# A change to a kernel

A Trainium2 kernel in Tile for eight cores. Each change is traced through the code before it is run; then its result is given, and at the end why.

## The inputs

From the reference program:

~~~python
D_MODEL = 1024
BATCH = 1
SEQ = 1024
DEPTH = 1
HEAD_DIM = 64
NSA_HEADS = 8
NSA_GROUPS = 2
NSA_REP = NSA_HEADS // NSA_GROUPS
CMP_BLOCK = 32
CMP_STRIDE = 16
CMP_HIDDEN = 256
SEL_BLOCK = 64
SEL_TOPK = 16
NSA_WINDOW = 512
NSA_QBLOCK = 128
SWA_HEADS = 8
SWA_KV_HEADS = 2
SWA_REP = SWA_HEADS // SWA_KV_HEADS
SWA_WINDOW = 128
SWA_QBLOCK = 128
D_FF = 4 * D_MODEL
NUM_BUCKETS = 32
MAX_DISTANCE = 1024
N_BIAS_HEADS = NSA_HEADS + SWA_HEADS
RMS_EPS = 1e-6
NSA_Q_DIM = NSA_HEADS * HEAD_DIM
NSA_KV_DIM = NSA_GROUPS * HEAD_DIM
SWA_Q_DIM = SWA_HEADS * HEAD_DIM
SWA_KV_DIM = SWA_KV_HEADS * HEAD_DIM
IN_SIZES = (NSA_Q_DIM,) + (NSA_KV_DIM,) * 6 + (3 * NSA_HEADS, SWA_Q_DIM, SWA_KV_DIM, SWA_KV_DIM, D_MODEL, D_MODEL)
IN_DIM = int(sum(IN_SIZES))
IN_OFFSETS = tuple(int(o) for o in np.cumsum(IN_SIZES)[:-1])
kernel_name = 'hybrid_nsa_swa_sink_gated_block'
_drawn_inputs = setup_float32
def setup_float32(seed: int = 0) -> dict:
    key = jax.random.key(0)
    ks = jax.random.split(key, 20)
    nrm = lambda k, shape, scale: jax.random.normal(k, shape, jnp.float32) * scale
    gain = lambda k: 1.0 + nrm(k, (DEPTH, D_MODEL), 0.05)
    cin = CMP_BLOCK * HEAD_DIM
    return {
        'x': nrm(ks[0], (BATCH, SEQ, D_MODEL), 1.0),
        'norm_mix_pre': gain(ks[1]),
        'norm_mix_post': gain(ks[2]),
        'norm_mlp_pre': gain(ks[3]),
        'norm_mlp_post': gain(ks[4]),
        'w_in': nrm(ks[5], (DEPTH, D_MODEL, IN_DIM), D_MODEL ** -0.5),
        'cmp_pos_k': nrm(ks[6], (DEPTH, CMP_BLOCK, HEAD_DIM), 0.5),
        'cmp_w1_k': nrm(ks[7], (DEPTH, cin, CMP_HIDDEN), cin ** -0.5),
        'cmp_w2_k': nrm(ks[8], (DEPTH, CMP_HIDDEN, HEAD_DIM), CMP_HIDDEN ** -0.5),
        'cmp_pos_v': nrm(ks[9], (DEPTH, CMP_BLOCK, HEAD_DIM), 0.5),
        'cmp_w1_v': nrm(ks[10], (DEPTH, cin, CMP_HIDDEN), cin ** -0.5),
        'cmp_w2_v': nrm(ks[11], (DEPTH, CMP_HIDDEN, HEAD_DIM), CMP_HIDDEN ** -0.5),
        'attn_sinks': nrm(ks[12], (DEPTH, SWA_HEADS), 0.5),
        'rel_bias': nrm(ks[13], (NUM_BUCKETS, N_BIAS_HEADS), 0.5),
        'w_up_nsa': nrm(ks[14], (DEPTH, NSA_Q_DIM, D_MODEL), NSA_Q_DIM ** -0.5),
        'w_up_swa': nrm(ks[15], (DEPTH, SWA_Q_DIM, D_MODEL), SWA_Q_DIM ** -0.5),
        'w_out': nrm(ks[16], (DEPTH, D_MODEL, D_MODEL), D_MODEL ** -0.5),
        'w_mlp_in': nrm(ks[17], (DEPTH, D_MODEL, D_FF), D_MODEL ** -0.5),
        'w_mlp_out': nrm(ks[18], (DEPTH, D_FF, D_MODEL), D_FF ** -0.5),
    }
def setup_float32(seed=0):
    import zlib
    import numpy as np
    out = dict(_drawn_inputs(seed))
    spreads = {}
    factors = {'attn_sinks': 8.0}
    for name, (base, spread) in spreads.items():
        noise = np.random.default_rng([zlib.crc32(name.encode()), seed]).standard_normal(out[name].shape)
        drawn = base * np.exp(spread * noise) if base else spread * noise
        out[name] = jnp.asarray(drawn.astype(out[name].dtype))
    for name, factor in factors.items():
        out[name] = (out[name] * factor).astype(out[name].dtype)
    return out
def setup_inputs():
    return {k: jnp.asarray(v).astype(jnp.bfloat16) for k, v in setup_float32(0).items()}
~~~

## The kernel

This version passes the check below. Parts that the changes do not touch are left out, as marked.

~~~python
import ml_dtypes
import numpy as np
from contextlib import ExitStack
import concourse.bass as bass
from concourse import mybir
from concourse.libnrt import (
    TRN2_NUM_CORES_PER_NODE,
    PhysicalAddress,
    get_dma_mask_from_physical,
    logical_to_physical_core_id,
)
BF = mybir.dt.bfloat16
F32 = mybir.dt.float32
ACT = mybir.ActivationFunctionType
ALU = mybir.AluOpType
AX = mybir.AxisListType
GROUPS = [list(range(8))]
EPS = 1e-6
MASKED = -1e30
DEN_MIN, DEN_MAX, BIAS_MAX = 1e-12, 1e20, 40.0
ALL_IN_RANGE = 128 * 32 + 32 * 16
GUARD_ENGINES = (mybir.EngineType.PE, mybir.EngineType.Activation, mybir.EngineType.DVE)
BRANCHES = ("win", "swa", "cmp", "slc")
OFF_Q, OFF_KV, OFF_GN, OFF_QS, OFF_GA, OFF_GB = 0, 512, 1280, 1304, 2072, 3096
BUCKET_STARTS = list(range(16)) + [16, 21, 27, 35, 46, 59, 77, 99, 128, 166, 216, 280, 363, 470, 609, 790]
def input_shard_spec():
    return {
        "x": (None, ("core_a", "core_b", "hbm"), None),
        "w_up_nsa": (None, None, "hbm"),
        "w_up_swa": (None, None, "hbm"),
        "w_out": (None, "hbm", None),
        "w_mlp_in": (None, None, "hbm"),
        "w_mlp_out": (None, "hbm", None),
    }
def bucket(d):
    return int(np.searchsorted(np.asarray(BUCKET_STARTS), d, side="right") - 1)
# ... lines 37 to 53 left out
def cmp_mask():
    n = np.arange(64)[:, None]
    i = np.arange(514)[None, :]
    return ((i >= 8 * n + 16) & (n < 63)).astype(ml_dtypes.bfloat16)
def bcast(ap, n):
    return ap.unsqueeze(len(ap.shape)).to_broadcast(list(ap.shape) + [n])
def core_of_rank(arm, rank):
    logical = arm.logical - arm.logical % 8 + rank
    return logical_to_physical_core_id(logical % TRN2_NUM_CORES_PER_NODE, arm.node_id_4 & 1, trn_type="TRN2")
def kernel(tc, ins, outs):
# ... lines 64 to 66 left out
    w_in_k = ins["w_in"][0].rearrange("(k p) c -> p k c", p=128)
    pid = nc.partition_id()
    rep = pid // 2
    half = pid % 2
# ... lines 71 to 78 left out
    with es:
# ... lines 80 to 85 left out
        dp = es.enter_context(tc.tile_pool(name="dp", bufs=1, space=bass.MemoryType.DRAM))
        e1 = ExitStack()
        bank = [e1.enter_context(tc.tile_pool(name="pbank", bufs=8, space=bass.MemoryType.PSUM))]
        def bank_tile(shape, dtype, name):
            return bank[0].tile(shape, dtype, name=name, tag="bank")
        def after(d, e):
            tc.add_manual_dep(d.ins, e.ins.name, mybir.DependencyInfo(mybir.DependencyClass.Sync, mybir.DependencyReason.DATA),
                              reason="keep the DMA queues short")
        class Exchange:
            def __init__(self, outs, sems):
                self.outs = [o[:] for o in outs]
                self.cm = tc.collective(replica_groups=GROUPS, shared_outs=self.outs, sems=sems)
                self.cc = self.cm.__enter__()
                self.free = list(self.cc.sems)
            def close(self):
                self.cm.__exit__(None, None, None)
            def gather(self, dst, src):
                sem = self.free.pop(0)
                inc = self.cc.remote_dma_broadcast_einops(dst, src, remote_sem=sem, repeat="R p f -> S p R f")
                self.cc.wait_inc(sem, inc, acquire=[dst])
            def scatter(self, dst, src):
                sem = self.free.pop(0)
                inc = self.cc.remote_dma_broadcast_einops(dst, src, remote_sem=sem, rearrange="R p S f -> S p R f")
                self.cc.wait_inc(sem, inc, acquire=[dst])
            def tell_entered(self, token):
                sem = self.free.pop(0)
                told = self.cc.remote_sem_update_broadcast(sem).ins
                self.told = (sem, told.remote_sem_inc(), token)
            def wait_entered(self):
                sem, inc, token = self.told
                self.cc.wait_inc(sem, inc, acquire=[token[:]])
            def swap_with_partner(self, dst, src):
                sem = self.free.pop(0)
                engines = set()
                for arm in tc.SwitchCoreId([mybir.EngineType.Pool], n=128):
                    me, peer = arm.pa.phys, core_of_rank(arm, arm.logical % 8 ^ 1)
                    mask = get_dma_mask_from_physical(me, peer)
                    to = PhysicalAddress.from_phys(peer)
                    self.cc.remote_dma(dst, src, remote_sem=sem, pid=to.pnc, routing_id=to.rid, dma_engine_mask=mask)
                    engines.add(bin(mask).count("1"))
                assert len(engines) == 1, engines
                self.cc.wait_inc(sem, engines.pop(), acquire=[dst])
            def send_to_rank0(self, dsts, srcs):
                def mask(arm, rank):
                    return get_dma_mask_from_physical(core_of_rank(arm, rank), core_of_rank(arm, 0))
# ... lines 131 to 141 left out
        u_all = cp.tile([128, 2, 8, 128], BF, name="u_all")
        uo, up_ = u_all[:, 0], u_all[:, 1]
        kvA = al.tile([128, 8, 520], BF, name="kvA")
        kvB = al.tile([128, 8, 520], BF, name="kvB")
        qr = al.tile([128, 8, 128], BF, name="qr")
        hr = al.tile([128, 8, 70], F32, name="hr")
        hT = al.tile([128, 8, 64], BF, name="hT")
        orT = cp.tile([128, 8, 256], BF, name="orT")
        first = Exchange([up_, kvA, kvB, qr, hr, hT, orT], 7)
        xt = cp.tile([128, 1024], BF, name="xt")
# ... lines 152 to 154 left out
        ident = cp.tile([128, 128], BF, name="ident")
        g_.dma_start(out=ident[:], in_=c_ident[:, :])
        gpre = al.tile([8, 128], BF, name="gpre")
        gpre2 = al.tile([8, 128], BF, name="gpre2")
        sy.dma_start(out=gpre[:], in_=ins["norm_mix_pre"][0].rearrange("(k p) -> k p", p=128))
        oh = al.tile([33, 2, 896], BF, name="oh")
        sy.dma_start(out=oh[:], in_=c_oh[bass.ds(half, 1)].rearrange("o b h c -> b (o h) c"))
        tab = al.tile([33, 16], BF, name="tab")
        v.memset(tab[32:33], MASKED)
        g_.dma_start(out=tab[0:32], in_=ins["rel_bias"][:, :])
        wA, wB = (al.tile([128, 8, 256], BF, name=nm) for nm in ("wA", "wB"))
        wQ = al.tile([128, 8, 512], BF, name="wQ")
# ... lines 167 to 170 left out
        wgn = al.tile([128, 8, 24], BF, name="wgn")
        later.append(sy.dma_start(out=wgn[:], in_=w_in_k[:, :, OFF_GN:OFF_GN + 24]))
        w1 = al.tile([128, 2, 2, 2, 256], BF, name="w1")
        pos = al.tile([32, 2, 2, 64], BF, name="pos")
        w2 = al.tile([128, 2, 2, 64], BF, name="w2")
        misc = al.tile([128, 644], BF, name="misc")
        flip, mask = misc[:, 0:128], misc[0:64, 128:642]
        later.append(sy.dma_start(out=misc[:], in_=c_misc[:, :]))
        def w1_dmas():
            for ty, nm in enumerate(("k", "v")):
                w1d = ins["cmp_w1_" + nm][0].rearrange("(m o d) h -> d m o h", m=4, d=64)
                for g in range(2):
                    sy.dma_start(out=w1[64 * g:64 * g + 64, ty].rearrange("d a i h -> d (a i) h").unsqueeze(2), in_=w1d[:, :, bass.ds(pid, 1), :])
        sinks = al.tile([128, 8], BF, name="sinks")
        lkv = [al.tile([128, 520], BF, name=f"lkv{i}") for i in range(2)]
        for loc in lkv:
            g_.memset(loc[:, 256:520], 1.0)
        hb = al.tile([128, 8, 70], F32, name="hb")
        g_.memset(hb[:, :, 63], 0.0)
        vc = al.tile([64, 132], BF, name="vc")
        g_.memset(vc[:], 1.0)
        qz = [[al.tile([128, 4, 2, 64], BF, name=f"q{i}{g}") for g in range(2)] for i in range(2)]
# ... lines 193 to 195 left out
        epst = cp.tile([128, 2], F32, name="epst")
        v.memset(epst[:, 0:1], EPS)
        v.memset(epst[:, 1:2], 4 * EPS)
        warm = cp.tile([128, 1], F32, name="warm")
        s.activation(warm[:], epst[:, 0:1], ACT.Sqrt)
        def rstd_of(ssq, scale, name, eps):
            r = cp.tile([128, 1], F32, name=name)
            s.activation(r[:], ssq[:], ACT.Sqrt, bias=eps, scale=scale)
            ri = cp.tile([128, 1], F32, name=name + "i")
            v.reciprocal(ri[:], r[:])
            return ri
        def square_sum(src, name):
            sq = cp.tile([128, 2], F32, name=name + "2")
            s.activation(junk[:, 0:512], src[:, 0:512], ACT.Square, accum_out=sq[:, 0:1])
            v.scalar_tensor_tensor(junk[:, 512:1024], src[:, 512:1024], 1.0, src[:, 512:1024], op0=ALU.mult, op1=ALU.mult, accum_out=sq[:, 1:2])
            sm = cp.tile([128, 1], F32, name=name)
            v.tensor_tensor(sm[:], sq[:, 0:1], sq[:, 1:2], op=ALU.add)
            return sm
        def scaled_rows(dst, src, r):
            v.tensor_scalar(dst[:, 0:640], src[:, 0:640], r[:], None, op0=ALU.mult)
            s.activation(dst[:, 640:1024], src[:, 640:1024], ACT.Copy, scale=r[:])
        def transposed_scaled(src, gcol, dst, cut=5):
            tps = []
            for lo, hi in ((0, cut), (cut, 8)):
                tp = bank_tile([128, 5, 128], BF, "tp")
                for k in range(lo, hi):
                    t.transpose(tp[:, k - lo, :], src[:, k * 128:(k + 1) * 128], ident[:])
                tps.append(tp)
            d = v.tensor_tensor(dst[:, 0:cut], tps[0][:, 0:cut], bcast(gT[:, gcol:gcol + cut], 128), op=ALU.mult)
            for k in range(cut, 8):
                s.activation(dst[:, k], tps[1][:, k - cut], ACT.Copy, scale=gT[:, gcol + k:gcol + k + 1])
            return d
        zero = cp.tile([128, 512], BF, name="zero")
        v.memset(zero[:], 0.0)
        def keep_warm(n):
            for _ in range(n):
                ps = bank_tile([128, 512], F32, "idle")
                t.matmul(ps[:], zero[:, 0:128], zero[:], start=True, stop=True)
        keep_warm(11)
        junk = cp.tile([128, 1024], BF, name="junk")
        rs0 = rstd_of(square_sum(xt, "ss"), 1.0 / 1024, "rs0", epst[:, 0:1])
        gT = cp.tile([128, 16], F32, name="gT")
        etm = al.tile([33, 4], BF, name="etm")
# ... lines 239 to 248 left out
        un = cp.tile([128, 1024], BF, name="un")
# ... lines 250 to 256 left out
        for ty, nm in enumerate(("k", "v")):
            g_.dma_start(out=pos[:, ty, 0, :], in_=ins["cmp_pos_" + nm][0])
            g_.dma_start(out=w2[:, ty], in_=ins["cmp_w2_" + nm][0].rearrange("(h p) d -> p h d", p=128))
        g_.dma_start(out=sinks[:], in_=ins["attn_sinks"][0].unsqueeze(0).to_broadcast([128, 8]))
        uu = (uo, up_)
        fsb = al.tile([2, 2, 896], BF, name="fsb")
# ... lines 263 to 266 left out
        fd = dp.tile([2, 2, 896], BF, name="fd")
        sy.dma_start(out=fd[:], in_=fsb[:])
        fda = fd[:]
        hank = al.tile([128, 2, 832], BF, name="hank")
        w1_dmas()
        for hk in range(2):
            skew = bass.AP(tensor=fda.tensor, offset=fda.offset + hk * 896, ap=[[1, 64], [1792, 2], [1, 832]])
            sy.dma_start(out=hank[64 * (1 - hk):64 * (1 - hk) + 64], in_=skew)
        sel = al.tile([128, 2, 8], BF, name="sel")
        for i in range(2):
            v.tensor_copy(out=sel[:, i].unsqueeze(2), in_=ident[:].rearrange("p (m c) -> p m c", c=8)[:, bass.ds(half * 8, 8), bass.ds(rep + 4 * i, 1)])
        s.activation(warm[:], epst[:, 0:1], ACT.Exp)
        def kv_banks():
            return [bank_tile([128, 2, 128], F32, "kvp") for _ in range(2)]
        def kv_matmuls(ps, w, q):
            for k in range(8):
                t.matmul(ps[0][:, q], w[:, k, 0:128], uu[q][:, k, :], start=(k == 0 and q == 0), stop=(k == 7), skip_group_check=True)
            for k in range(8):
                t.matmul(ps[1][:, q], uu[q][:, k, :], w[:, k, 128:256], start=(k == 0 and q == 0), stop=(k == 7), skip_group_check=True)
        def kv_out(ps, i, every):
            loc = lkv[i]
            s.activation(loc[:, 0:256].rearrange("p (t c) -> p t c", t=2), ps[0][:], ACT.Copy)
            d = v.tensor_copy(out=loc[:, 256:520].rearrange("p (t c) -> p t c", t=2)[:, :, 2:130], in_=ps[1][:])
            first.gather(every[:], loc[:])
            return d
        def q_matmuls(q):
            for k4 in range(2):
                for r in range(4):
                    wr = wQ[:].rearrange("p k (g r d) -> p k g r d", g=2, r=4)[:, :, :, r, :]
                    for k in range(4 * k4, 4 * k4 + 4):
                        for g in range(2):
                            t.matmul(qp[r % 2][64 * g:64 * g + 64, r // 2, q, :], wr[:, k, g], uu[q][:, k, :],
                                     start=(k == 0 and q == 0 and r < 2), stop=(k == 7), skip_group_check=True)
        psA = kv_banks()
        kv_matmuls(psA, wA, 0)
        pos_ps = bank_tile([128, 2, 32], BF, "pos_ps")
        def positions():
            for ty in range(2):
                v.tensor_copy(out=pos[:, ty, 1], in_=pos[:, ty, 0])
                t.transpose(pos_ps[:, ty], pos[:, ty].rearrange("o g d -> o (g d)"), ident[0:32, 0:32])
            posT = al.tile([128, 2, 32], F32, name="posT")
            v.tensor_copy(out=posT[:], in_=pos_ps[:])
            posc = al.tile([128, 2, 2, 2], F32, name="posc")
            v.tensor_copy(out=posc[:].rearrange("p y a i -> p y (a i)").unsqueeze(3), in_=posT[:].rearrange("p y (m o) -> p y m o", m=4)[:, :, :, bass.ds(pid, 1)])
            return posc
        qp = [bank_tile([128, 2, 2, 128], F32, "qp") for _ in range(2)]
        q_matmuls(0)
        kv_matmuls(psA, wA, 1)
        kv_out(psA, 0, kvA)
        qsrc = al.tile([128, 4, 2, 2, 64], BF, name="qsrc")
        q_matmuls(1)
        for r in range(4):
            src = qp[r % 2][:, r // 2].rearrange("p q (h j) -> p h q j", h=2)
            if r % 2 == 0:
                v.tensor_copy(out=qsrc[:, r], in_=src)
            else:
                s.activation(qsrc[:, r], src, ACT.Copy)
        first.scatter(qr[:], qsrc[:].rearrange("p r h q j -> p (r h) (q j)"))
        posc = positions()
        psB = kv_banks()
        for q in range(2):
            kv_matmuls(psB, wB, q)
        lastB = kv_out(psB, 1, kvB)
        def key_tile(hi, kt):
            return 2 * (kt // 2) + hi, (kt % 2) ^ hi
        def k_of(kvx, hi, kt):
            r, q = key_tile(hi, kt)
            return kvx[:, r, 128 * q:128 * q + 128]
        def v_of(kvx, hi, kt, g):
            r, q = key_tile(hi, kt)
            o = 256 + 132 * q + 1 + 65 * g
            return kvx[:, r, o:o + 65]
# ... lines 339 to 342 left out
        for q in range(2):
            for k in range(8):
                t.matmul(gnp[:, q, :], wgn[:, k, :], uu[q][:, k, :], start=(k == 0 and q == 0), stop=(k == 7), skip_group_check=True)
        ebs = al.tile([128, 2, 512], BF, name="ebs")
        ebn = al.tile([128, 2, 320], BF, name="ebn")
        ebw = al.tile([128, 2, 128], BF, name="ebw")
# ... lines 349 to 356 left out
        gnt = al.tile([24, 2, 2, 64], BF, name="gnt")
        s.activation(gnt[:], gnp[:].rearrange("p q (h j) -> p h q j", h=2), ACT.Tanh, scale=0.5)
        def gates_for_heads():
            gtp = pac.tile([128, 2, 24], BF, name="gtp", tag="acc")
            for h in range(2):
                t.transpose(gtp[:, h, :], gnt[:, h].rearrange("p q j -> p (q j)"), ident[0:24, 0:24])
            for h in range(2):
                for g in range(2):
                    v.tensor_copy(out=hb[:, :, 64:70].rearrange("p (r h) (g b) -> p h g r b", h=2, g=2)[:, h, g],
                                  in_=gtp[:, h, :].rearrange("p (g r b) -> p g r b", g=2, r=4)[:, g])
        floor = al.tile([128, 4, 2, 4], F32, name="floor")
        g_.memset(floor[:], DEN_MIN)
        g_.tensor_scalar(floor[:, 2, :, 0], misc[:, 642:644][:, bass.ds(half, 1)].to_broadcast([128, 2]), -DEN_MIN, DEN_MIN, op0=ALU.mult, op1=ALU.add)
        ones = al.tile([128, 1], BF, name="ones")
        g_.memset(ones[:], 1.0)
        tok = al.tile([32, 16], BF, name="tok")
        tok2 = al.tile([32, 16], BF, name="tok2")
        tcnt = al.tile([32, 1], F32, name="tcnt")
        tcntb = al.tile([32, 1], BF, name="tcntb")
        def check_biases():
            v.tensor_scalar(tok[:], tab[0:32], BIAS_MAX, None, op0=ALU.is_le)
            v.scalar_tensor_tensor(tok2[:], tab[0:32], -BIAS_MAX, tok[:], op0=ALU.is_ge, op1=ALU.mult, accum_out=tcnt[:])
            v.tensor_copy(out=tcntb[:], in_=tcnt[:])
        dens = al.tile([128, 4, 2, 4], F32, name="dens")
        keep_warm(5)
        esink = al.tile([128, 8], F32, name="esink")
        s.activation(esink[:], sinks[:], ACT.Exp)
        qT = [[q[:].rearrange("p k q j -> p (k q j)") for q in qs] for qs in qz]
        def queries(i):
            q4 = qr[:].rearrange("p (k i) (q j) -> p k i q j", i=2, q=2)[:, :, i]
            for g in range(2):
                q = qz[i][g]
                p0 = slice(64 * g, 64 * g + 64)
                if i == 0:
                    v.tensor_copy(out=q[p0], in_=q4[p0])
                else:
                    for tl in range(2):
                        s.activation(q[p0, :, tl, :], q4[p0, :, 1 - tl, :], ACT.Copy)
        queries(0)
        xc = al.tile([128, 2, 2, 64], BF, name="xc")
        xp = al.tile([128, 2, 2, 2, 64], BF, name="xp")
        def compress_inputs():
            kca = kvA[:].rearrange("p (k i) f -> p k i f", i=2)[:, :, 0, 0:256].rearrange("p k (q m c) -> p k q m c", q=2, c=8)
            for i in range(2):
                for q in range(2):
                    v.tensor_copy(out=xc[:, 0, i].rearrange("p (k q n) -> p k q n", k=4, q=2)[:, :, q].unsqueeze(3),
                                  in_=kca[:, :, q, bass.ds(half * 8, 8), bass.ds(rep + 4 * i, 1)])
            vsel = psm.tile([128, 8, 2, 8], F32, name="vsel", tag="sm")
            for tt in range(8):
                r, q = key_tile(0, tt)
                t.matmul(vsel[:, tt].rearrange("p i n -> p (i n)"), kvA[:, r, 256 + 132 * q + 2:256 + 132 * q + 130],
                         sel[:].rearrange("p i n -> p (i n)"), start=(tt == 0), stop=True, skip_group_check=True)
            v.tensor_copy(out=xc[:, 1].rearrange("p i (t n) -> p t i n", t=8), in_=vsel[:])
            for ab in range(2):
                v.tensor_tensor(xp[:, ab].rearrange("p y i n -> p y i n")[:, :, :, 0:63], xc[:, :, :, ab:63 + ab], bcast(posc[:, :, ab], 63), op=ALU.add)
        def hidden_partials():
            hp = [psm.tile([128, 2, 2, 64], F32, name="hp", tag="sm") for g in range(2)]
            for ty in range(2):
                for ht in range(2):
                    for ab in range(2):
                        for i in range(2):
                            for g in range(2):
                                t.matmul(hp[g][:, ht, ty, 0:63], w1[64 * g:64 * g + 64, ty, ab, i, 128 * ht:128 * ht + 128],
                                         xp[64 * g:64 * g + 64, ab, ty, i, 0:63],
                                         start=(i == 0 and ht == 0 and ty == 0 and ab == 0), stop=(ab == 1 and i == 1), skip_group_check=True)
            for g in range(2):
                dst = hb[:, :, 0:63].rearrange("p (h y g) n -> p g h y n", y=2, g=2)[:, g]
                (s.copy if g else v.tensor_copy)(out=dst, in_=hp[g][:, :, :, 0:63])
            first.scatter(hr[:], hb[:])
        def hidden_gelu():
            h4 = al.tile([128, 4, 64], F32, name="h4")
            g_.tensor_tensor(h4[:], hr[:, 0:4, 0:64], hr[:, 4:8, 0:64], op=ALU.add)
            h2 = al.tile([128, 2, 64], F32, name="h2")
            g_.tensor_tensor(h2[:], h4[:, 0:2], h4[:, 2:4], op=ALU.add)
            hx = al.tile([128, 64], F32, name="hx")
            g_.tensor_tensor(hx[:], h2[:, 0], h2[:, 1], op=ALU.add)
            hq = al.tile([128, 64], F32, name="hq")
            g_.tensor_tensor(hq[:], hx[:], hx[:], op=ALU.mult)
            g_.tensor_scalar(hq[:], hq[:], 0.044715, 1.0, op0=ALU.mult, op1=ALU.add)
            g_.tensor_tensor(hq[:], hq[:], hx[:], op=ALU.mult)
            return hx, hq
        def hidden_out(hx, hq):
            ht_ = al.tile([128, 64], F32, name="ht_")
            s.activation(ht_[:], hq[:], ACT.Tanh, scale=0.7978845608028654)
            g_.tensor_scalar(ht_[:], ht_[:], 0.5, 0.5, op0=ALU.mult, op1=ALU.add)
            hg = al.tile([128, 64], BF, name="hg")
            g_.tensor_tensor(hg[:], ht_[:], hx[:], op=ALU.mult)
            first.gather(hT[:], hg[:])
        kcT = al.tile([128, 64], BF, name="kcT")
        def compressed_kv():
            kvc = pmm.tile([128, 2, 512], F32, name="kvc", tag="mm")
            for g in range(2):
                for ht in range(2):
                    t.matmul(kvc[64 * g:64 * g + 64, 0, 0:64], w2[:, 0, ht, :], hT[:, 4 * ht + g, :], start=(ht == 0), stop=(ht == 1), skip_group_check=True)
            for g in range(2):
                for ht in range(2):
                    t.matmul(kvc[0:64, 1, 64 * g:64 * g + 64], hT[:, 4 * ht + 2 + g, :], w2[:, 1, ht, :], start=(ht == 0 and g == 0), stop=(ht == 1), skip_group_check=True)
            v.tensor_copy(out=kcT[:], in_=kvc[:, 0, 0:64])
            v.tensor_copy(out=vc[:, 2:130], in_=kvc[0:64, 1, 0:128])
        bulk = []
        def load(dst, src, dep=None):
            d = sy.dma_start(out=dst, in_=src)
            for e in ([bulk[-2]] if len(bulk) >= 2 else []) + ([dep] if dep is not None else []):
                after(d, e)
            bulk.append(d)
        wG = [wp.tile([128, 8, 512], BF, name=f"wG{i}") for i in range(2)]
        for ab, o in ((1, OFF_GB), (0, OFF_GA)):
            for i in range(2):
                load(wG[ab][:, 4 * i:4 * i + 4], w_in_k[:, 4 * i:4 * i + 4, bass.ds(half * 512 + o, 512)], dep=lastB)
        wup = [None, None]
        for ab, nm in ((1, "w_up_swa"), (0, "w_up_nsa")):
            wt = wp.tile([128, 4, 512], BF, name=nm)
            wv = ins[nm][0].rearrange("(g r d) c -> g d r c", g=2, r=4)
            for g in range(2):
                load(wt[64 * g:64 * g + 64], wv[g])
            wup[ab] = wt
        wout = wp.tile([128, 4, 1024], BF, name="wout")
        wov = ins["w_out"][0].rearrange("(k p) c -> p k c", p=128)
        for i in range(2):
            load(wout[:, 2 * i:2 * i + 2], wov[:, 2 * i:2 * i + 2])
        gB = []
        for nm in ("norm_mix_post", "norm_mlp_post"):
            gb = wp.tile([128, 1024], BF, name="gB" + nm)
            load(gb[:], ins[nm][0].unsqueeze(0).to_broadcast([128, 1024]))
            gB.append(gb)
        w1v = ins["w_mlp_in"][0].rearrange("(k p) c -> p k c", p=128)
        w2v = ins["w_mlp_out"][0].rearrange("(k p) c -> p k c", p=128)
        wm1 = [wp.tile([128, 8, 512], BF, name=f"wm1_{i}") for i in range(4)]
        def load_wm1(pieces, dep=None):
            for n in pieces:
                i, k = n // 2, n % 2
                load(wm1[i][:, 4 * k:4 * k + 4], w1v[:, 4 * k:4 * k + 4, 512 * i:512 * i + 512], dep=dep)
        load_wm1(range(3))
        e1.close()
        e2 = ExitStack()
        pmm = e2.enter_context(tc.tile_pool(name="pmm", bufs=2, space=bass.MemoryType.PSUM, reuse_waits="tile"))
        pac = e2.enter_context(tc.tile_pool(name="pac", bufs=1, space=bass.MemoryType.PSUM, reuse_waits="tile"))
        psm = e2.enter_context(tc.tile_pool(name="psm", bufs=2, space=bass.MemoryType.PSUM, reuse_waits="tile"))
        gsel = al.tile([128, 3, 2, 4], F32, name="gsel")
        esel = al.tile([128, 2], F32, name="esel")
        def gate_values():
            for b in range(3):
                v.tensor_scalar(gsel[:, b], hr[:, :, 64:70].rearrange("p (k i) (g b) -> p g k i b", i=2, b=3)[:, :, :, 0, b], 0.5, 0.5, op0=ALU.mult, op1=ALU.add)
            v.tensor_copy(out=esel[:].unsqueeze(2), in_=esink[:].rearrange("p (g r) -> p g r", g=2)[:, :, bass.ds(rep, 1)])
        class Branch:
            def __init__(self, nm, gate, sink=False):
                self.nm, self.gate, self.sink = nm, gate, sink
                self.acc = None
                self.o = al.tile([128, 4, 2, 64], BF, name="o" + nm)
                self.den = dens[:, BRANCHES.index(nm)]
            def sums(self, sink_term=None):
                base = self.acc[:]
                dn = bass.AP(tensor=base.tensor, offset=base.offset, ap=[base.ap[0], [577, 2], [66, 4]])
                if self.sink:
                    v.tensor_tensor(self.den, dn, bcast(esel[:], 4) if sink_term is None else sink_term, op=ALU.add)
                else:
                    v.tensor_scalar(self.den, dn, 1e-30, None, op0=ALU.max)
            def normalize(self, cf=None):
                a4 = self.acc[:, :, 0:264].rearrange("p g (q c) -> p g q c", c=66)[:, :, :, 1:65]
                if cf is None:
                    cf = ap_.tile([128, 2, 4], F32, name="cf")[:]
                    v.reciprocal(cf, self.den)
                    if self.gate is not None:
                        v.tensor_tensor(cf, cf, gsel[:, self.gate], op=ALU.mult)
                v.tensor_tensor(self.o[:].rearrange("p q g d -> p g q d"), a4, bcast(cf, 64), op=ALU.mult)
            def finish(self):
                self.sums()
                self.normalize()
        class Step:
            rows = 128
            def __init__(self, br, kvx, hi, q, eb, bias, width, kts):
                self.br, self.kvx, self.hi, self.q, self.eb, self.bias = br, kvx, hi, q, eb, bias
                self.parts, off = [], 0
                for kt in kts:
                    j0, j1 = 64 * kt, min(512, 64 * kt + width)
                    self.parts.append((kt, j0, j1, off))
                    off += j1 - j0
                self.n = off
                self.first = kts[0] == 0
                self.last = kts[-1] == 7
            def scores(self):
                self.st = pmm.tile([128, 2, 512], F32, name="st", tag="mm")
                for kt, j0, j1, off in self.parts:
                    for g in range(2):
                        t.matmul(self.st[:, g, off:off + j1 - j0], k_of(self.kvx, self.hi, kt), self.q[g][:, j0:j1], start=True, stop=True)
            def full_scores(self, less=None):
                self.st = pmm.tile([128, 2, 512], F32, name="st", tag="mm")
# ... lines 544 to 556 left out
            def max_into(self, mx):
                for kt, j0, j1, off in self.parts:
                    w = mx[:, :, j0:j1]
                    v.tensor_tensor(w, w, self.st[:, :, off:off + j1 - j0], op=ALU.max)
            def full_exp(self):
                self.pt = ap_.tile([128, 2, 512], BF, name="pt")
                s.activation(self.pt[:, :, 0:self.n], self.st[:, :, 0:self.n], ACT.Exp, scale=0.125)
            def exp(self):
                n = self.n
                self.pt = ap_.tile([128, 2, 512], BF, name="pt")
                s.activation(self.pt[:, :, 0:n], self.st[:, :, 0:n], ACT.Exp, scale=0.125)
                for kt, j0, j1, off in self.parts:
                    w = self.pt[:, :, off:off + j1 - j0]
                    v.tensor_tensor(w, w, self.eb[:, :, 0:j1 - j0], op=ALU.mult)
            def products(self):
                if self.first:
                    self.br.acc = pac.tile([128, 2, 512], F32, name="acc", tag="acc")
                pieces = [(g, qt, kt, off - j0, max(j0, 128 * qt), min(j1, 128 * qt + 128))
                          for kt, j0, j1, off in self.parts for g in range(2) for qt in range(4)]
                pieces = sorted((p for p in pieces if p[4] < p[5]), key=lambda p: p[4] - p[5])
                for g, qt, kt, o, a, b in pieces:
                    t.matmul(self.br.acc[a - 128 * qt:b - 128 * qt, g, 66 * qt + g:66 * qt + g + 65], self.pt[:, g, o + a:o + b],
                             v_of(self.kvx, self.hi, kt, g), start=(kt == 0 and qt == 0), stop=(kt == 7), skip_group_check=True)
        pc = al.tile([64, 2, 512], BF, name="pc")
        class CmpStep:
            last = True
            rows = 64
            def __init__(self, br, q):
                self.br, self.q = br, q
            def scores(self):
                self.st = pmm.tile([64, 2, 512], F32, name="stc", tag="mm")
                for g in range(2):
                    t.matmul(self.st[:, g, :], kcT[:], self.q[g], start=True, stop=True)
            def full_scores(self, less=None):
                self.st = pmm.tile([64, 2, 512], F32, name="stc", tag="mm")
                for g in range(2):
                    t.matmul(self.st[:, g, :], kcT[:], self.q[g], start=True, stop=True, skip_group_check=True)
                    t.matmul(self.st[:, g, :], ident[0:64, 0:64], away[:], start=False, stop=True, skip_group_check=True)
                    if less is not None:
                        for qt in range(4):
                            t.matmul(self.st[:, g, 128 * qt:128 * qt + 128], less[:, g, qt, 0:64], ident[:], start=False, stop=True, skip_group_check=True)
            def max_into(self, mx):
                v.tensor_tensor(mx[0:64], mx[0:64], self.st[:], op=ALU.max)
            def full_exp(self):
                self.pt = pc
                s.activation(self.pt[:], self.st[:], ACT.Exp, scale=0.125)
            def exp(self):
                self.pt = pc
                for g in range(2):
                    s.activation(self.pt[:, g], self.st[:, g], ACT.Exp, scale=0.125)
                    v.tensor_tensor(self.pt[:, g, :], self.pt[:, g, :], mask[:, bass.ds(half, 512)], op=ALU.mult)
            def products(self):
                self.br.acc = pmm.tile([128, 2, 512], F32, name="accc", tag="mm")
                for g in range(2):
                    for qt in range(4):
                        t.matmul(self.br.acc[:, g, 66 * qt + g:66 * qt + g + 65], self.pt[:, g, 128 * qt:128 * qt + 128], vc[:, 1 + 65 * g:66 + 65 * g],
                                 start=(qt == 0), stop=True, skip_group_check=True)
        def evacuate(ps, w, k4, engine_copy):
            engine_copy(out=oS[:, k4, 0, w].rearrange("p k q j -> p k (q j)"), in_=ps)
        def for_odd_cores(w):
            for q in range(2):
                v.tensor_copy(out=oS[:, :, 1, w, q, :], in_=oS[:, :, 0, w, 1 - q, :])
        def transposed(dst, qts, os_, first_, last):
            for i, o in enumerate(os_):
                for n, qt in enumerate(qts):
                    t.matmul(dst[:, n, :], o[:, qt].rearrange("p g d -> p (g d)"), ident[:], start=(first_ and i == 0 and n == 0),
                             stop=(last and i == len(os_) - 1), skip_group_check=True)
        def swa_out():
            ps = pmm.tile([128, 4, 128], F32, name="ops", tag="mm")
            transposed(ps, range(4), [swa.o], True, True)
            evacuate(ps[:], 0, slice(0, 4), v.tensor_copy)
            for_odd_cores(0)
        def nsa_banks():
            return pmm.tile([128, 2, 128], F32, name="opsa", tag="mm"), pac.tile([128, 2, 128], F32, name="opsb", tag="acc")
        def nsa_transposed(ps, os_, first_, last):
            for h in range(2):
                transposed(ps[h], (2 * h, 2 * h + 1), os_, first_, last)
        def nsa_out(ps, second_copy):
            evacuate(ps[0][:], 1, slice(0, 2), v.tensor_copy)
            evacuate(ps[1][:], 1, slice(2, 4), second_copy)
            for_odd_cores(1)
        def guarded_softmax(br, steps):
# ... lines 639 to 644 left out
            row = ap_.tile([128, 2, 4], F32, name="row")
            for g in range(2):
                tp = psm.tile([128, 4, 128], BF, name="tpx", tag="sm")
# ... lines 648 to 653 left out
            some = ap_.tile([128, 2, 4], F32, name="some")
            v.tensor_scalar(some[:], row[:], MASKED, None, op0=ALU.is_gt)
            neg = ap_.tile([128, 2, 4], BF, name="neg")
# ... lines 657 to 664 left out
            if br.sink:
                sk = ap_.tile([128, 2, 4], F32, name="sk")
# ... lines 667 to 676 left out
        gts = [cp.tile([128, 4, 256], BF, name=f"gt{ab}") for ab in range(2)]
        def gate_work(chunks):
            if True:
                for ab, c2 in chunks:
                    gp = psm.tile([128, 2, 256], F32, name="gp", tag="sm")
                    for ct in range(2):
                        for k in range(8):
                            c = 2 * c2 + ct
                            t.matmul(gp[:, ct, :].rearrange("p (q j) -> p q j", q=2), wG[ab][:, k, 128 * c:128 * c + 128], u_all[:, :, k, :],
                                     start=(k == 0 and ct == 0), stop=(k == 7), skip_group_check=True)
                            if k % 2 == 1:
                                if True:
                                    if (ct, k) == (1, 7):
                                        ready.append((gts[ab][:, 2 * c2:2 * c2 + 2], gp))
                                    yield
        filler = gate_work(((1, 0), (1, 1), (0, 0)))
        ready = []
        def gate_tanh():
            while ready:
                dst, gp = ready.pop()
                s.activation(dst, gp[:], ACT.Tanh, scale=0.5)
        def fill(n):
            for _ in range(n):
                next(filler, None)
        oS = al.tile([128, 4, 2, 2, 2, 64], BF, name="oS")
        hcell = []
        idle_ps = []
        def idle(n):
            if not idle_ps:
                idle_ps.append(psm.tile([128, 512], F32, name="idle", tag="sm"))
            for _ in range(n):
                t.matmul(idle_ps[0][:], zero[:, 0:128], zero[:], start=True, stop=True)
        hooks = {
            0: lambda: (compress_inputs(), gates_for_heads(), idle(1)),
            1: lambda: (idle(6), hidden_partials()),
            2: lambda: (queries(1), check_biases()),
            4: lambda: (hcell.extend(hidden_gelu()), gate_values()),
            5: lambda: hidden_out(*hcell),
            10: compressed_kv,
        }
        steps[0].scores()
        for i, st in enumerate(steps):
            if i + 1 < len(steps):
                steps[i + 1].scores()
            st.exp()
            gate_tanh()
            if i in hooks:
                hooks[i]()
            if i:
                steps[i - 1].products()
                if steps[i - 1].last and steps[i - 1].br is not slc:
                    steps[i - 1].br.finish()
            if i >= 1 and st is not steps[-1]:
                fill(2 if i < 8 else 1)
            if i == 8:
                swa_out()
        steps[-1].products()
        slc.sums()
        cmpr.sums()
        rc = ap_.tile([128, 2, 2, 4], F32, name="rc")
        v.reciprocal(rc[:], dens[:, 2:4])
        fine = al.tile([128, 32], F32, name="fine")
        cnt = al.tile([128, 1], F32, name="cnt")
        cntb = al.tile([128, 1], BF, name="cntb")
# ... lines 741 to 744 left out
        slc.normalize(rc[:, 1])
        v.tensor_copy(out=cntb[:], in_=cnt[:])
        cmpr.normalize(rc[:, 0])
        fill(6)
        total = psm.tile([1, 1], F32, name="total", tag="sm")
        t.matmul(total[:], cntb[:], ones[:], start=True, stop=False)
        t.matmul(total[:], tcntb[:], ones[0:32], start=False, stop=True)
        count = al.tile([1, 1], mybir.dt.int32, name="count")
        v.tensor_copy(out=count[:], in_=total[:])
        ops = nsa_banks()
        nsa_transposed(ops, [win.o, slc.o], True, False)
        gate_tanh()
        nsa_transposed(ops, [cmpr.o], False, True)
        nsa_out(ops, s.copy)
        in_range = nc.values_load(count[0:1, 0:1], engines=GUARD_ENGINES)
        def last_gates():
            for _ in gate_work(((0, 1),)):
                pass
            gate_tanh()
        with tc.If(in_range == ALL_IN_RANGE, preferred_fallthrough_block=True) as safe:
            last_gates()
            ps = psm.tile([128, 512], F32, name="idle", tag="sm")
            for _ in range(7):
                t.matmul(ps[:], zero[:, 0:128], zero[:], start=True, stop=True)
        with safe.Else():
            last_gates()
            v.tensor_scalar(hank[:], hank[:], 8.0, None, op0=ALU.mult)
            away = al.tile([64, 512], BF, name="away")
            v.tensor_scalar(away[:], mask[:, bass.ds(half, 512)], 1.0, -8 * MASKED, op0=ALU.subtract, op1=ALU.mult)
            sink8 = al.tile([128, 2], F32, name="sink8")
            v.tensor_scalar(sink8[:].unsqueeze(2), sinks[:].rearrange("p (g r) -> p g r", g=2)[:, :, bass.ds(rep, 1)], 8.0, None, op0=ALU.mult)
            for br in (win, swa, slc, cmpr):
                guarded_softmax(br, [st for st in steps if st.br is br])
# ... lines 778 to 785 left out
        bank[0] = es.enter_context(tc.tile_pool(name="pbank2", bufs=8, space=bass.MemoryType.PSUM, reuse_waits="tile"))
        second_in = {nm: cp.tile(sh, BF, name=nm) for nm, sh in (("zrcv", [128, 2, 512]), ("u2_1", [128, 8, 128]), ("frcv", [128, 2, 512]))}
        entered = [cp.tile([128, 1], BF, name=f"entered{i}") for i in range(2)]
# ... lines 789 to 793 left out
        wm2 = [m2p.tile([128, 4, 1024], BF, name=f"wm2_{i}") for i in range(4)]
        def load_wm2(pieces, dep):
            for n in pieces:
                i, k = n // 2, n % 2
                load(wm2[i][:, 2 * k:2 * k + 2], w2v[:, 4 * i + 2 * k:4 * i + 2 * k + 2, :], dep=dep)
        fin = [m2p.tile([128, 8, 256], BF, name=f"fin{c}") for c in range(4)]
        second = Exchange(list(second_in.values()) + [entered[0]], 4)
        second.tell_entered(entered[0])
        ysw = cp.tile([128, 4, 256], BF, name="ysw")
        yT = cp.tile([128, 4, 256], BF, name="yT")
        for ab in (1, 0):
# ... lines 805 to 818 left out
        def pair_sum(matmuls, nm, columns, early):
            part = [bank_tile([128, 512], F32, nm + "p") for _ in range(2)]
            snd = cp.tile([128, 2, 512], BF, name=nm + "snd")
# ... lines 822 to 829 left out
            def add_partner():
                for ps, c in zip(own, columns):
                    t.matmul(ps[:], ident[:], rcv[:, c], start=False, stop=True)
                    yield
# ... lines 834 to 844 left out
        def normed(ps, nm, products=()):
            nonlocal rz_i
            sq = cp.tile([128, len(ps)], F32, name=nm + "sq")
            for n, part in enumerate(ps):
                s.activation(junk[:, 0:part.shape[1]], part[:], ACT.Square, accum_out=sq[:, n:n + 1])
                if n < len(products):
                    products[n]()
            sm = cp.tile([128, 1], F32, name=nm + "sm")
            rz_i = v.tensor_reduce(sm[:], sq[:], axis=AX.X, op=ALU.add)
            return sm
        def z_part(ps, q, columns, last):
            for k in range(4):
                t.matmul(ps[:], yT[:, k, 128 * q:128 * q + 128], wout[:, k, columns], start=(k == 0), stop=(last and k == 3))
        z = pair_sum(z_part, "z", (slice(0, 512), slice(512, 1024)), False)
        zg = cp.tile([128, 1024], BF, name="zg")
# ... lines 860 to 866 left out
        h1 = cp.tile([128, 1024], BF, name="h1")
# ... lines 868 to 870 left out
        u2 = [cp.tile([128, 8, 128], BF, name="u2_0"), second_in["u2_1"]]
        transposed_scaled(h1, 8, u2[0])
        second.swap_with_partner(u2[1][:], u2[0][:])
        v2 = cp.tile([128, 1], F32, name="v2")
        v.tensor_scalar(v2[:], square_sum(h1, "ss2")[:], 1.0 / 1024, EPS, op0=ALU.mult, op1=ALU.add)
        eps2 = cp.tile([128, 1], F32, name="eps2")
# ... lines 877 to 879 left out
        hid = m2p.tile([128, 16, 2, 128], BF, name="hid")
        for q, i in [(0, 0), (0, 1), (1, 0), (1, 1), (0, 2), (1, 2), (0, 3), (1, 3)]:
# ... lines 882 to 885 left out
            rl = bp.tile([128, 4, 128], BF, name="rl")
            s.activation(rl[:], ps[:], ACT.Relu)
            v.tensor_tensor(hid[:, 4 * i:4 * i + 4, q], rl[:], rl[:], op=ALU.mult)
        def f_part(ps, q, columns, last):
            for k in range(16):
                t.matmul(ps[:], hid[:, k, q, :], wm2[k // 4][:, k % 4, columns], start=(k == 0), stop=(last and k == 15))
        fg = cp.tile([128, 1024], F32, name="fg")
        fsq = cp.tile([128, 3], F32, name="fsq")
        scaled_f = []
        def f_ready(ps, c):
            n = len(scaled_f)
            s.activation(junk[:, 0:c.stop - c.start], ps[:], ACT.Square, accum_out=fsq[:, n:n + 1])
            scaled_f.append(lambda: v.tensor_tensor(fg[:, c], ps[:], gB[1][:, c], op=ALU.mult))
            if c.stop < 1024:
                scaled_f[-1]()
# ... lines 901 to 905 left out
        fsm = cp.tile([128, 1], F32, name="fsm")
# ... lines 907 to 909 left out
        ho = cp.tile([128, 1024], BF, name="ho")
        for c in range(4):
            cs = slice(256 * c, 256 * c + 256)
            v.scalar_tensor_tensor(ho[:, cs], fg[:, cs], rf[:], h1[:, cs], op0=ALU.mult, op1=ALU.add)
        third.send_to_rank0(fin, [ho[:, 256 * c:256 * c + 256] for c in range(4)])
        third.wait_entered()
        third.close()
        ov = out.rearrange("(r j h) d -> h j r d", r=8, h=2)
        for c in range(4):
            for h in range(2):
                s.dma_start(out=ov[h, :, 0, 256 * c:256 * c + 256], in_=ho[64 * h:64 * h + 64, 256 * c:256 * c + 256])
        for c in range(4):
            for h in range(2):
                sy.dma_start(out=ov[h, :, 1:8, 256 * c:256 * c + 256], in_=fin[c][64 * h:64 * h + 64, 1:8])
~~~

## The check

Each version is built for the chip and then run in the instruction-level simulator with its race detector on. The run must end, and the outputs must be finite and agree with the reference within bounds. A version can fail by a data race, a semaphore race, a deadlock, NaN or inf, wrong values, a read of memory that it has not written, or a refusal by the build. The simulator fills memory that was never written with NaN and refuses most reads of bytes that still belong to an earlier tile. Tile gives a tile its slot at its first write; tiles of one tag take their slots in the order in which the code first writes them, while other ready work may be reordered; a deadlock over slots is found when the kernel is built.

## Change 1, to the kernel above

~~~diff
--- before.py
+++ after.py
@@ -300,6 +300,7 @@
         psA = kv_banks()
         kv_matmuls(psA, wA, 0)
         pos_ps = bank_tile([128, 2, 32], BF, "pos_ps")
+        posc_i = None
         def positions():
             for ty in range(2):
                 v.tensor_copy(out=pos[:, ty, 1], in_=pos[:, ty, 0])
@@ -307,7 +308,8 @@
             posT = al.tile([128, 2, 32], F32, name="posT")
             v.tensor_copy(out=posT[:], in_=pos_ps[:])
             posc = al.tile([128, 2, 2, 2], F32, name="posc")
-            v.tensor_copy(out=posc[:].rearrange("p y a i -> p y (a i)").unsqueeze(3), in_=posT[:].rearrange("p y (m o) -> p y m o", m=4)[:, :, :, bass.ds(pid, 1)])
+            nonlocal posc_i
+            posc_i = v.tensor_copy(out=posc[:].rearrange("p y a i -> p y (a i)").unsqueeze(3), in_=posT[:].rearrange("p y (m o) -> p y m o", m=4)[:, :, :, bass.ds(pid, 1)])
             return posc
         qp = [bank_tile([128, 2, 2, 128], F32, "qp") for _ in range(2)]
         q_matmuls(0)
@@ -410,18 +412,16 @@
             for ab in range(2):
                 v.tensor_tensor(xp[:, ab].rearrange("p y i n -> p y i n")[:, :, :, 0:63], xc[:, :, :, ab:63 + ab], bcast(posc[:, :, ab], 63), op=ALU.add)
         def hidden_partials():
-            hp = [psm.tile([128, 2, 2, 64], F32, name="hp", tag="sm") for g in range(2)]
+            hp = psm.tile([128, 2, 2, 2, 64], F32, name="hp", tag="sm")
             for ty in range(2):
                 for ht in range(2):
                     for ab in range(2):
                         for i in range(2):
                             for g in range(2):
-                                t.matmul(hp[g][:, ht, ty, 0:63], w1[64 * g:64 * g + 64, ty, ab, i, 128 * ht:128 * ht + 128],
+                                t.matmul(hp[:, ht, ty, g, 0:63], w1[64 * g:64 * g + 64, ty, ab, i, 128 * ht:128 * ht + 128],
                                          xp[64 * g:64 * g + 64, ab, ty, i, 0:63],
-                                         start=(i == 0 and ht == 0 and ty == 0 and ab == 0), stop=(ab == 1 and i == 1), skip_group_check=True)
-            for g in range(2):
-                dst = hb[:, :, 0:63].rearrange("p (h y g) n -> p g h y n", y=2, g=2)[:, g]
-                (s.copy if g else v.tensor_copy)(out=dst, in_=hp[g][:, :, :, 0:63])
+                                         start=(i == 0 and ht == 0 and ty == 0 and ab == 0 and g == 0), stop=(ab == 1 and i == 1), skip_group_check=True)
+            v.tensor_copy(out=hb[:, :, 0:63], in_=hp[:].rearrange("p h y g n -> p (h y g) n")[:, :, 0:63])
             first.scatter(hr[:], hb[:])
         def hidden_gelu():
             h4 = al.tile([128, 4, 64], F32, name="h4")
@@ -462,7 +462,7 @@
         wG = [wp.tile([128, 8, 512], BF, name=f"wG{i}") for i in range(2)]
         for ab, o in ((1, OFF_GB), (0, OFF_GA)):
             for i in range(2):
-                load(wG[ab][:, 4 * i:4 * i + 4], w_in_k[:, 4 * i:4 * i + 4, bass.ds(half * 512 + o, 512)], dep=lastB)
+                load(wG[ab][:, 4 * i:4 * i + 4], w_in_k[:, 4 * i:4 * i + 4, bass.ds(half * 512 + o, 512)], dep=posc_i if ab else lastB)
         wup = [None, None]
         for ab, nm in ((1, "w_up_swa"), (0, "w_up_nsa")):
             wt = wp.tile([128, 4, 512], BF, name=nm)
@@ -708,12 +708,13 @@
                 t.matmul(idle_ps[0][:], zero[:, 0:128], zero[:], start=True, stop=True)
         hooks = {
             0: lambda: (compress_inputs(), gates_for_heads(), idle(1)),
-            1: lambda: (idle(6), hidden_partials()),
+            1: lambda: (fill(8), hidden_partials(), gate_tanh()),
             2: lambda: (queries(1), check_biases()),
             4: lambda: (hcell.extend(hidden_gelu()), gate_values()),
             5: lambda: hidden_out(*hcell),
             10: compressed_kv,
         }
+        FILL = (0, 0, 1, 1, 1, 1, 1, 1, 1, 1, 1, 1, 0)
         steps[0].scores()
         for i, st in enumerate(steps):
             if i + 1 < len(steps):
@@ -727,7 +728,7 @@
                 if steps[i - 1].last and steps[i - 1].br is not slc:
                     steps[i - 1].br.finish()
             if i >= 1 and st is not steps[-1]:
-                fill(2 if i < 8 else 1)
+                fill(FILL[i])
             if i == 8:
                 swa_out()
         steps[-1].products()
@@ -915,9 +916,9 @@
         third.wait_entered()
         third.close()
         ov = out.rearrange("(r j h) d -> h j r d", r=8, h=2)
-        for c in range(4):
+        for n in range(2):
             for h in range(2):
-                s.dma_start(out=ov[h, :, 0, 256 * c:256 * c + 256], in_=ho[64 * h:64 * h + 64, 256 * c:256 * c + 256])
+                s.dma_start(out=ov[h, :, 0, 512 * n:512 * n + 512], in_=ho[64 * h:64 * h + 64, 512 * n:512 * n + 512])
         for c in range(4):
             for h in range(2):
                 sy.dma_start(out=ov[h, :, 1:8, 256 * c:256 * c + 256], in_=fin[c][64 * h:64 * h + 64, 1:8])
~~~

### Trace

1. Hunks in order.
 - `posc_i = None`, then `nonlocal posc_i` in `positions()`: the handle of the copy into `posc` is kept.
 - `hidden_partials`: two tiles `hp` [128,2,2,64] F32, tag "sm", become one [128,2,2,2,64]. `start` gains `and g == 0`. Two evacuating copies become one on VectorE into `hb[:, :, 0:63]`.
 - `wG[1]` loads depend on `posc_i` instead of `lastB`; `wG[0]` keeps `lastB`.
 - Hook 1: `idle(6)` becomes `fill(8)`, and a `gate_tanh()` follows the partials.
 - `FILL` replaces `2 if i < 8 else 1`.
 - The last stores of `ho`: four column pieces become two, on the scalar queue.

2. Is `posc_i` bound before use? `posc = positions()` runs before `kv_out(psB, 1, kvB)` and well before the `load` loop, and `nonlocal` precedes the only assignment in the function. `after(d, e)` reads `e.ins`; `lastB` is also what a `v.tensor_copy` returned, so the kind matches. The `posc` copy needs `posT`, then `pos_ps`, then `pos`, whose DMA is on `g_`, not behind the `sy` loads. No cycle: the `wG[1]` loads merely become eligible earlier. `wG` tiles are written only by these loads. Closed.

3. Size of the new `hp`. Per partition 2*2*2*64*4 = 2048 bytes, exactly one 2 KiB bank. Each matmul output is 63 columns of F32, 252 bytes, inside it. The pool keeps two "sm" slots, and `vsel` (8*2*8*4 = 512 bytes) and `gp` (2*256*4 = 2048 bytes) are no larger than a bank. Space closes.

4. Do the flags accumulate correctly if the matmuls run one after another? First trip, ty=0, ht=0, ab=0, i=0: g=0 has `start=True`, M=128, so all four quadrants of the bank have their bits cleared and columns 0:63 are overwritten. g=1, same loop values, has `start=False`, writes columns 64:127, finds clear bits and overwrites. Middle trip, ty=0, ht=1, ab=0, i=0: columns 256 on, bits still clear, overwrite. Last trip, ty=1, ht=1, ab=1, i=1: both g add a fourth term. Groups use disjoint columns, and only the first one clears. In serial order the sums are right.

5. Can the two g matmuls of one trip actually be serial? Their operands are `w1[64 * g:64 * g + 64, ...]` and `xp[64 * g:64 * g + 64, ...]`. K is 64: g=0 uses partitions 0:64, array rows 0-63; g=1 uses partitions 64:128, array rows 64-127. By the Trainium skill's TensorE page the row tile follows from the operands' start partition, and matmuls in distinct row groups run concurrently, a few ns apart. The stream is g=0, g=1, g=0, g=1, thirty-two matmuls with neighbours always in different row tiles.
 Before the change, g=0 wrote `hp[0]` and g=1 wrote `hp[1]`, two tiles in two banks, so each row tile had its own bank. Now both write `hp[:, ht, ty, g, 0:63]`, the same bank over the same 128 partitions.

6. Does anything order them? No semaphore stands between matmuls; both are on the TensorE queue, and the tile framework leaves two TensorE instructions on queue order only, which it documents as insufficient across row tiles into one bank. The columns are disjoint, but that does not help: the skill's PSUM page says different row tiles cannot access one bank at the same time, software must synchronise them, and measured writes of this kind raise the collision error at four or more F32 columns. Here there are 63 columns. The pairs are adjacent, so no spacing work intervenes. This is a PSUM bank conflict, first at the pair ty=ht=ab=i=0.
 The start flag compounds it: the clear by g=0 and the unflagged write by g=1 overlap as well.

7. Do the other printed matmuls show such a pattern, to test the reading? `kvc` in `compressed_kv` uses K=128 operands `w2[:, 0, ht, :]` with outputs at `64 * g`: column tiles, allowed in one bank on disjoint partitions. `q_matmuls` likewise has K=128 and outputs split by partitions. `Step.scores` uses full 128-partition `q` operands; CmpStep's products have rows 0:64 only. `total` pairs K=128 with K=32 at row 0, whose rows overlap rather than sit in separate tiles. None puts disjoint row tiles in one bank; only the new `hp` does.

8. The evacuation: `hp` viewed as `(h y g)`, 8 by 64, cut to 63, into `hb[:, :, 0:63]`, [128,8,63] on both sides. The removed lines mapped `(h y g)` with y=2, g=2 in the same order. VectorE has one PSUM input. `hb[:, :, 63]` is memset and 64:70 come from `gates_for_heads`. Closed.

9. Slots of "sm" around hook 1. Writes in order: `vsel`, `idle`, `gp` (1,0), `hp`, `gp` (1,1), `gp` (0,0), `total`. `fill(8)`: yields at odd k, four per ct, so the eighth yield follows (ct,k) = (1,7) and `ready` has the first `gp`. `hp` takes the other slot; the seven former matmuls of `idle` are now one, which nothing reads. `gate_tanh()` then frees the first `gp`, and the copy frees `hp`. No cyclic wait.

10. `FILL` count. The generator yields 3*8 = 24 times. Now 8 in hook 1, FILL[2..11] gives 10, and the final `fill(6)` gives 6: 24. The third `gp` reaches `ready` before the next `gate_tanh()`. The line building `steps` is left out, so the bound of index i is not visible; thirteen entries serve up to fourteen steps.

11. Output stores: n=0,1 and h=0,1 cover columns 0:512 and 512:1024 and both 64-row halves. `ho` is fully written by its four column pieces, and the destinations of the `sy` stores are rows 1:8, disjoint. Closed.

12. Weighing: hunks for `posc_i`, fill, copy and stores hold. The merged `hp` places row tiles 0-63 and 64-127 in one bank with no ordering; that stands on every schedule keeping the PE stream in issue order, and it comes before any result could be compared. The forecast is a data race in the form of a PSUM bank conflict, with wrong sums only as its consequence.

Verdict before the run: it fails with a data race (chance of passing: 8 in 100).

### Result

The version failed with a data race.

~~~text
concourse.bass_interp.WorkerRaceCondition: Worker process crashed during simulation: 3 (exit code 1), 5 (exit code 1), 6 (exit code 1), 7 (exit code 1)
Worker 3 raised bass_rust.PsumBankConflict: PSUM bank conflict (core 2): PE WRITE(hp_793) and the earlier PE WRITE(hp_793) both use PSUM bank 6, partitions 0-31, and nothing orders them: the earlier instruction is PE instruction #560 and engine PE is only synchronized with PE instructions through #522. PSUM collision: two Tensor Engine matmuls from different row tiles (stationary operands at SBUF partitions 0 and 64, tiling mode 64x128) write the same PSUM bank quadrant (partitions 0-127 and 0-127) without ordering. The PE array runs different row tiles of one tiling mode concurrently; on trn2 [cut]
Prior Instruction I-794 :  PE Matmult wait:S[DVE_88]>=35 out=[dt.float32@hp_793_set:[[512, 128], [1, 63]]] in=[dt.bfloat16@xp_688_set:[[512, 64], [1, 63]], dt.bfloat16@w1_152_set:[[2048, 64], [1, 128]]] start_tensor_calc=True stop_tensor_calc=False tile_size=(64, 128) tile_position=(0, 0) ldweights=False  layer=timed_kernel
Current Instruction I-795 :  PE Matmult out=[dt.float32@hp_793_set+64:[[512, 128], [1, 63]]] in=[dt.bfloat16@xp_688_set+32768:[[512, 64], [1, 63]], dt.bfloat16@w1_152_set+131072:[[2048, 64], [1, 128]]] start_tensor_calc=False stop_tensor_calc=False tile_size=(64, 128) tile_position=(64, 0) ldweights=False  layer=timed_kernel
Prior Instruction Traceback:
File "kernel.py", line 725, in kernel
hooks[i]()
File "kernel.py", line 711, in <lambda>
1: lambda: (fill(8), hidden_partials(), gate_tanh()),
File "kernel.py", line 421, in hidden_partials
t.matmul(hp[:, ht, ty, g, 0:63], w1[64 * g:64 * g + 64, ty, ab, i, 128 * ht:128 * ht + 128],
~~~

## Trying a fix

Steps 5 and 6 found this: instructions #560 (I-794, tile_position (0, 0)) and I-795 ((64, 0)) are the g=0 and g=1 matmuls into hp_793, bank 6, 64 columns apart. Here each row tile gets its own bank; an "mm" tile supplies two and keeps one tile and one copy.

~~~diff
--- before.py
+++ after.py
@@ -413,5 +413,5 @@
                 v.tensor_tensor(xp[:, ab].rearrange("p y i n -> p y i n")[:, :, :, 0:63], xc[:, :, :, ab:63 + ab], bcast(posc[:, :, ab], 63), op=ALU.add)
         def hidden_partials():
-            hp = psm.tile([128, 2, 2, 2, 64], F32, name="hp", tag="sm")
+            hp = pmm.tile([128, 2, 8, 64], F32, name="hp", tag="mm")
             for ty in range(2):
                 for ht in range(2):
@@ -419,8 +419,8 @@
                         for i in range(2):
                             for g in range(2):
-                                t.matmul(hp[:, ht, ty, g, 0:63], w1[64 * g:64 * g + 64, ty, ab, i, 128 * ht:128 * ht + 128],
+                                t.matmul(hp[:, g, 2 * ht + ty, 0:63], w1[64 * g:64 * g + 64, ty, ab, i, 128 * ht:128 * ht + 128],
                                          xp[64 * g:64 * g + 64, ab, ty, i, 0:63],
-                                         start=(i == 0 and ht == 0 and ty == 0 and ab == 0 and g == 0), stop=(ab == 1 and i == 1), skip_group_check=True)
-            v.tensor_copy(out=hb[:, :, 0:63], in_=hp[:].rearrange("p h y g n -> p (h y g) n")[:, :, 0:63])
+                                         start=(i == 0 and ht == 0 and ty == 0 and ab == 0), stop=(ab == 1 and i == 1), skip_group_check=True)
+            v.tensor_copy(out=hb[:, :, 0:63].rearrange("p (a g) n -> p g a n", g=2), in_=hp[:, :, 0:4, 0:63])
             first.scatter(hr[:], hb[:])
         def hidden_gelu():
~~~

Each g now has its own 2 KiB bank and its own clearing start, so row tiles never share one. The tile is 4096 bytes, exactly an "mm" slot. In hook 1 it follows step 1's exponentials, and its copy is written before the next scores and needs nothing behind them, so no cycle arises. The copy reads only written columns, in order (g, h, y), and the rearranged destination puts them into `hb` in order (h, y, g). The built FILL schedule is unchanged; a hidden later fault is the remaining risk. Chance of passing: 88 in 100.

The patched version passed the check.

The run confirms that a bank for each half removes the collision, and that the build finds slots for the larger tile; the patched version was not run on a chip. It cures the fault without added waits between matmuls, and the single tile and single copy stay. Given up is the use of the "sm" tag: `hp` now holds one of the two score slots until its copy. No other printed place needs mending.

## Why change 1 failed

The deciding rule is in the Trainium skill's PSUM page: different row tiles of one tiling mode run concurrently and may not write one bank quadrant unordered. Before the change the two tiles in `hp` kept them in separate banks, not any wait.

A chip would be harmed too: the skill measured error 1004 for such writes at four or more fp32 columns; here there are 63 (not run).

The trace in hindsight. The forecast of the trace was right. Step 5 decided it, by reading the row tiles from the operands' partitions, and step 6 closed it with the skill's rule and named the pair that failed first.

Step 2 and steps 8 to 11 cleared the other hunks, and the patched version passed with those for `posc_i`, the fills and the stores unchanged; no run tested any of them alone. Step 10's count, 8 + 10 + 6 = 24, needs `steps` to have at least thirteen entries, because the last step makes no fill in the loop; the lines that build `steps` are left out.

To carry over. When PSUM tiles are merged into one bank, read the row tiles of the matmuls that write it from the start partitions of their SBUF operands. Where two matmuls lie in different row tiles of one tiling mode and write the same 32-partition quadrant of the bank, disjoint columns and queue order do not separate them.
